# Interleaving the extra expert units among the fixed ones, with their weights gathered by indirect DMA from the GpSimd queue

A Trainium2 kernel in raw Bass, reviewed for correctness before it was run.

## The reference

~~~python
import jax, jax.numpy as jnp
from jax import lax
import numpy as np
D_MODEL = 1024
BATCH = 1
SEQ = 512
DEPTH = 1
CHUNK = 64
NORM_EPS = 1e-6
N_HEADS_A = 4
HEAD_DIM_A = 128
KEY_DIM_A = N_HEADS_A * HEAD_DIM_A
VAL_DIM_A = N_HEADS_A * HEAD_DIM_A
CONV_WIDTH = 4
CONV_DIM = 2 * KEY_DIM_A + VAL_DIM_A
N_Q_HEADS_B = 8
N_KV_HEADS_B = 2
GQA_GROUP = N_Q_HEADS_B // N_KV_HEADS_B
HEAD_DIM_B = 64
Q_DIM_B = N_Q_HEADS_B * HEAD_DIM_B
KV_DIM_B = N_KV_HEADS_B * HEAD_DIM_B
WINDOW = 128
WINDOW_CHUNKS = WINDOW // CHUNK
IN_PROJ_WIDTHS = (CONV_DIM, VAL_DIM_A, N_HEADS_A, N_HEADS_A, Q_DIM_B, KV_DIM_B, KV_DIM_B, D_MODEL, D_MODEL)
IN_PROJ_DIM = sum(IN_PROJ_WIDTHS)
N_EXPERT_GROUPS = 4
EXPERTS_PER_GROUP = 4
N_EXPERTS = N_EXPERT_GROUPS * EXPERTS_PER_GROUP
TOP_K_IN_GROUP = 2
D_FF_EXPERT = 256
kernel_name = "hybrid_deltanet_swa_hmoe_block"
def rms_norm(x, w):
    xf = x.astype(jnp.float32)
    y = xf * lax.rsqrt(jnp.mean(xf * xf, axis=-1, keepdims=True) + NORM_EPS)
    return (y * w.astype(jnp.float32)).astype(x.dtype)
def l2_normalize(x):
    xf = x.astype(jnp.float32)
    return (xf * lax.rsqrt(jnp.sum(xf * xf, axis=-1, keepdims=True) + NORM_EPS)).astype(x.dtype)
def causal_depthwise_conv(x, w):
    return lax.conv_general_dilated(
        x, w[:, None, :].astype(x.dtype), window_strides=(1,),
        padding=[(w.shape[0] - 1, 0)], dimension_numbers=('NWC', 'WIO', 'NWC'),
        feature_group_count=x.shape[-1])
def alibi_slopes(n_heads):
    return jnp.exp2(-8.0 * (jnp.arange(n_heads, dtype=jnp.float32) + 1.0) / n_heads)
def gated_delta_rule(q, k, v, g, beta):
    out_dtype = v.dtype
    f32 = jnp.float32
    b, s, h, dk = q.shape
    dv = v.shape[-1]
    nc = s // CHUNK
    def chunks(t):
        return t.astype(f32).reshape(b, nc, CHUNK, h, -1).transpose(0, 1, 3, 2, 4)
    q = chunks(q) * dk ** -0.5
    k = chunks(k)
    v = chunks(v)
    g = chunks(g[..., None])[..., 0]
    beta = chunks(beta[..., None])[..., 0]
    G = jnp.cumsum(g, axis=-1)
    idx = jnp.arange(CHUNK)
    causal = idx[:, None] >= idx[None, :]
    strict = idx[:, None] > idx[None, :]
    decay = jnp.exp(jnp.where(causal, G[..., :, None] - G[..., None, :], -jnp.inf))
    kk = jnp.einsum('bnhid,bnhjd->bnhij', k, k)
    a_mat = jnp.where(strict, beta[..., :, None] * kk * decay, 0.0) + jnp.eye(CHUNK, dtype=f32)
    rhs = jnp.concatenate([v * beta[..., None], k * (beta * jnp.exp(G))[..., None]], axis=-1)
    sol = lax.linalg.triangular_solve(a_mat, rhs, left_side=True, lower=True, unit_diagonal=True)
    u, w = sol[..., :dv], sol[..., dv:]
    qk = jnp.where(causal, jnp.einsum('bnhid,bnhjd->bnhij', q, k) * decay, 0.0)
    q_dec = q * jnp.exp(G)[..., None]
    k_dec = k * jnp.exp(G[..., -1:] - G)[..., None]
    chunk_decay = jnp.exp(G[..., -1])
    def step(state, inp):
        u_c, w_c, qk_c, qd_c, kd_c, cd_c = inp
        v_new = u_c - jnp.einsum('bhcd,bhde->bhce', w_c, state)
        o_c = jnp.einsum('bhcd,bhde->bhce', qd_c, state) + jnp.einsum('bhij,bhje->bhie', qk_c, v_new)
        state = state * cd_c[..., None, None] + jnp.einsum('bhcd,bhce->bhde', kd_c, v_new)
        return state, o_c
    xs = (jnp.moveaxis(u, 1, 0), jnp.moveaxis(w, 1, 0), jnp.moveaxis(qk, 1, 0),
          jnp.moveaxis(q_dec, 1, 0), jnp.moveaxis(k_dec, 1, 0), jnp.moveaxis(chunk_decay, 1, 0))
    state0 = jnp.zeros((b, h, dk, dv), f32)
    _, o = lax.scan(step, state0, xs)
    return o.transpose(1, 0, 3, 2, 4).reshape(b, s, h, dv).astype(out_dtype)
def sliding_window_attention(q, k, v, sinks):
    f32 = jnp.float32
    b, s = q.shape[:2]
    nc = s // CHUNK
    band_len = WINDOW_CHUNKS * CHUNK
    qc = q.reshape(b, nc, CHUNK, N_KV_HEADS_B, GQA_GROUP, HEAD_DIM_B)
    def band(t):
        tc = t.reshape(b, nc, CHUNK, N_KV_HEADS_B, HEAD_DIM_B)
        tp = jnp.pad(tc, ((0, 0), (WINDOW_CHUNKS - 1, 0), (0, 0), (0, 0), (0, 0)))
        return jnp.concatenate([tp[:, i:i + nc] for i in range(WINDOW_CHUNKS)], axis=2)
    kb, vb = band(k), band(v)
    scores = jnp.einsum('bnqhgd,bnkhd->bnhgqk', qc, kb).astype(f32) * HEAD_DIM_B ** -0.5
    q_pos = (WINDOW_CHUNKS - 1) * CHUNK + jnp.arange(CHUNK)
    k_pos = jnp.arange(band_len)
    dist = jnp.abs(q_pos[:, None] - k_pos[None, :]).astype(f32)
    slopes = alibi_slopes(N_Q_HEADS_B).reshape(N_KV_HEADS_B, GQA_GROUP)
    scores = scores - slopes[:, :, None, None] * dist
    key_chunk = jnp.arange(nc)[:, None] + k_pos[None, :] // CHUNK - (WINDOW_CHUNKS - 1)
    valid = key_chunk >= 0
    scores = jnp.where(valid[None, :, None, None, None, :], scores, -jnp.inf)
    sink = jnp.broadcast_to(sinks.astype(f32).reshape(N_KV_HEADS_B, GQA_GROUP, 1, 1),
                            scores.shape[:-1] + (1,))
    probs = jax.nn.softmax(jnp.concatenate([scores, sink], axis=-1), axis=-1)[..., :-1]
    out = jnp.einsum('bnhgqk,bnkhd->bnqhgd', probs.astype(v.dtype), vb)
    return out.reshape(b, s, Q_DIM_B)
def hierarchical_moe(h, w_rg, b_rg, w_re, b_re, w_gate, w_up, w_down):
    f32 = jnp.float32
    b, s, d = h.shape
    t = h.reshape(b * s, d)
    grp_prob = jax.nn.softmax((t @ w_rg).astype(f32) + b_rg.astype(f32), axis=-1)
    grp_p, grp_idx = lax.top_k(grp_prob, 1)
    exp_logits = ((t @ w_re).astype(f32) + b_re.astype(f32)).reshape(-1, N_EXPERT_GROUPS, EXPERTS_PER_GROUP)
    grp_onehot = jax.nn.one_hot(grp_idx[:, 0], N_EXPERT_GROUPS, dtype=f32)
    in_group = jnp.einsum('tg,tge->te', grp_onehot, exp_logits)
    top_logits, top_local = lax.top_k(in_group, TOP_K_IN_GROUP)
    weights = grp_p * jax.nn.softmax(top_logits, axis=-1)
    expert_id = grp_idx * EXPERTS_PER_GROUP + top_local
    combine = jnp.einsum('tk,tke->te', weights,
                         jax.nn.one_hot(expert_id, N_EXPERTS, dtype=f32)).astype(h.dtype)
    out = jnp.zeros_like(t)
    for gi in range(N_EXPERT_GROUPS):
        e = slice(gi * EXPERTS_PER_GROUP, (gi + 1) * EXPERTS_PER_GROUP)
        act = jax.nn.silu(jnp.einsum('td,edf->tef', t, w_gate[e])) * jnp.einsum('td,edf->tef', t, w_up[e])
        out = out + jnp.einsum('tef,efd->td', act * combine[:, e, None], w_down[e])
    return out.reshape(b, s, d)
def setup_inputs(seed: int = 0) -> dict:
    key = jax.random.key(seed)
    ks = jax.random.split(key, 20)
    f32 = jnp.float32
    L = DEPTH
    def dense(k, shape, fan_in):
        return jax.random.normal(k, shape, f32) * fan_in ** -0.5
    def gain(k, shape):
        return 1.0 + 0.02 * jax.random.normal(k, shape, f32)
    dt = jnp.exp(jax.random.uniform(ks[5], (L, N_HEADS_A), f32, jnp.log(1e-3), jnp.log(1e-1)))
    return {
        "x": jax.random.normal(ks[0], (BATCH, SEQ, D_MODEL), f32),
        "norm_mix_w": gain(ks[1], (L, D_MODEL)),
        "w_in": dense(ks[2], (L, D_MODEL, IN_PROJ_DIM), D_MODEL),
        "conv_w": dense(ks[3], (L, CONV_WIDTH, CONV_DIM), CONV_WIDTH),
        "a_log": jnp.log(jax.random.uniform(ks[4], (L, N_HEADS_A), f32, 1.0, 16.0)),
        "dt_bias": dt + jnp.log(-jnp.expm1(-dt)),
        "delta_norm_w": gain(ks[6], (L, HEAD_DIM_A)),
        "sinks": 0.5 * jax.random.normal(ks[7], (L, N_Q_HEADS_B), f32),
        "w_out_a": dense(ks[8], (L, VAL_DIM_A, D_MODEL), VAL_DIM_A),
        "w_out_b": dense(ks[9], (L, Q_DIM_B, D_MODEL), Q_DIM_B),
        "w_out": dense(ks[10], (L, D_MODEL, D_MODEL), D_MODEL),
        "norm_ffn_w": gain(ks[11], (L, D_MODEL)),
        "w_router_group": dense(ks[12], (L, D_MODEL, N_EXPERT_GROUPS), D_MODEL),
        "b_router_group": 0.01 * jax.random.normal(ks[13], (L, N_EXPERT_GROUPS), f32),
        "w_router_expert": dense(ks[14], (L, D_MODEL, N_EXPERTS), D_MODEL),
        "b_router_expert": 0.01 * jax.random.normal(ks[15], (L, N_EXPERTS), f32),
        "w_gate": dense(ks[16], (L, N_EXPERTS, D_MODEL, D_FF_EXPERT), D_MODEL),
        "w_up": dense(ks[17], (L, N_EXPERTS, D_MODEL, D_FF_EXPERT), D_MODEL),
        "w_down": dense(ks[18], (L, N_EXPERTS, D_FF_EXPERT, D_MODEL), D_FF_EXPERT),
        "norm_final_w": gain(ks[19], (D_MODEL,)),
    }
def reference(x, norm_mix_w, w_in, conv_w, a_log, dt_bias, delta_norm_w, sinks, w_out_a, w_out_b, w_out,
              norm_ffn_w, w_router_group, b_router_group, w_router_expert, b_router_expert,
              w_gate, w_up, w_down, norm_final_w):
    f32 = jnp.float32
    b, s, _ = x.shape
    split_points = np.cumsum(IN_PROJ_WIDTHS)[:-1].tolist()
    for layer in range(DEPTH):
        h = rms_norm(x, norm_mix_w[layer])
        proj = h @ w_in[layer]
        qkv_a, z_a, beta_a, alpha_a, q_b, k_b, v_b, gate_a, gate_b = jnp.split(proj, split_points, axis=-1)
        qkv_a = jax.nn.silu(causal_depthwise_conv(qkv_a, conv_w[layer]))
        q_a, k_a, v_a = jnp.split(qkv_a, [KEY_DIM_A, 2 * KEY_DIM_A], axis=-1)
        q_a = l2_normalize(q_a.reshape(b, s, N_HEADS_A, HEAD_DIM_A))
        k_a = l2_normalize(k_a.reshape(b, s, N_HEADS_A, HEAD_DIM_A))
        v_a = v_a.reshape(b, s, N_HEADS_A, HEAD_DIM_A)
        beta = jax.nn.sigmoid(beta_a.astype(f32))
        log_decay = -jnp.exp(a_log[layer].astype(f32)) * jax.nn.softplus(
            alpha_a.astype(f32) + dt_bias[layer].astype(f32))
        o_a = gated_delta_rule(q_a, k_a, v_a, log_decay, beta)
        o_a = rms_norm(o_a, delta_norm_w[layer]) * jax.nn.silu(z_a.reshape(b, s, N_HEADS_A, HEAD_DIM_A))
        y_a = o_a.reshape(b, s, VAL_DIM_A) @ w_out_a[layer]
        o_b = sliding_window_attention(q_b.reshape(b, s, N_Q_HEADS_B, HEAD_DIM_B),
                                       k_b.reshape(b, s, N_KV_HEADS_B, HEAD_DIM_B),
                                       v_b.reshape(b, s, N_KV_HEADS_B, HEAD_DIM_B),
                                       sinks[layer])
        y_b = o_b @ w_out_b[layer]
        merged = jax.nn.sigmoid(gate_a) * y_a + jax.nn.sigmoid(gate_b) * y_b
        x = x + merged @ w_out[layer]
        x = x + hierarchical_moe(rms_norm(x, norm_ffn_w[layer]), w_router_group[layer], b_router_group[layer],
                                 w_router_expert[layer], b_router_expert[layer],
                                 w_gate[layer], w_up[layer], w_down[layer])
    return rms_norm(x, norm_final_w)
_drawn_inputs = setup_inputs
def setup_inputs(seed=0):
    import zlib
    import numpy as np
    out = dict(_drawn_inputs(seed))
    spreads = {}
    factors = {'norm_mix_w': 2.678,
     'delta_norm_w': 12.297,
     'sinks': 64.0,
     'b_router_group': 54.081,
     'b_router_expert': 38.696,
     'norm_final_w': 8.067,
     'norm_ffn_w': 8.0}
    for name, (base, spread) in spreads.items():
        noise = np.random.default_rng([zlib.crc32(name.encode()), seed]).standard_normal(out[name].shape)
        drawn = base * np.exp(spread * noise) if base else spread * noise
        out[name] = __import__('jax').numpy.asarray(drawn.astype(out[name].dtype))
    for name, factor in factors.items():
        out[name] = (out[name] * factor).astype(out[name].dtype)
    return out
~~~

## The kernel before

This version passed the check below.

Parts that the change does not touch are left out, as marked.

~~~python
from contextlib import ExitStack
import numpy as np
import concourse.bass as bass
from concourse import mybir
F32 = mybir.dt.float32
F32R = mybir.dt.float32r
ALU = mybir.AluOpType
ACT = mybir.ActivationFunctionType
AX = mybir.AxisListType
P = 128
D = 1024
S = 512
KT = D // P
TT = S // P
CHUNK = 64
HA, DA = 4, 128
KEYS_A = HA * DA
CONV = 3 * KEYS_A
TAPS = 4
HB, DB = 8, 64
KVB = 2
GRP = HB // KVB
WIN = 3 * CHUNK
NG, EG = 4, 4
NE = NG * EG
FF = 256
EPS = 1e-6
NEG = -1.0e30
C_Z = CONV
C_BA = C_Z + KEYS_A
C_QB = C_BA + 2 * HA
C_KV = C_QB + HB * DB
C_GA = C_KV + 2 * KVB * DB
C_GB = C_GA + D
U = 2048
RING = 2
U_SIDE = 9
U_BRANCH = U_SIDE + 2 + 8
U_OUT = U_BRANCH + 4
UNITS_PRE = U_OUT + 4
ITEMS = 2 * U_SIDE
Z_ITEMS = KEYS_A // P
SIDE_ITEMS = 2 * (U_BRANCH - U_SIDE)
CONV_ITEMS = CONV // P
NORM_ITEMS = 2 * HA
KIND_G, KIND_U, KIND_D = 0, 1, 2
OVER = 2 * S // P - 1
UNITS = NE + OVER
EXPERT_RING = 8
UH = U // 2
BF16 = mybir.dt.bfloat16
I32 = mybir.dt.int32
EMPTY = 8192.0
def build(nc, a, out):
    ctx = ExitStack()
    cursor = [16512]
    def at(name, shape, dt, offset):
        return nc.alloc_sbuf_tensor_at(name, shape, dt, offset=offset)
    def region(nbytes):
        o = cursor[0]
        cursor[0] += (nbytes + 31) // 32 * 32
        return o
    def new(name, shape, dt=F32):
        return at(name, shape, dt, region(int(np.prod(shape[1:])) * 4))
    with ctx:
        def sem(name):
            return ctx.enter_context(nc.semaphore(name))
# ... lines 68 to 167 left out
        dpos = rt("extra_position_of_choice", [P, 2 * TT])
        zf = rt("extra_shifted", [P, OVER, 2 * TT])
        zq = rt("extra_rank", [P, OVER + 1, 2 * TT], BF16)
        past = rt("extra_past", [P, OVER, NE])
        pex = rt("extra_expert", [P, OVER])
        idf = rt("row_index_f", [P, 4, 2])
        assert rt_at[0] <= r_o + 4 * TT * D + 64, rt_at[0] - r_o
# ... lines 175 to 200 left out
        rw_raw = new("router_raw", [P, KT, NG + NE])
        prio = new("index_priority", [P, EG])
        before = new("earlier_tokens", [P, P])
        row_i = new("index_row_i", [P, P], I32)
        part_i = new("partition_i", [P, 1], I32)
        slot_n = new("extra_numbers", [P, OVER])
        slot_c = new("extra_offsets", [P, OVER])
        tile_n = new("unit_thresholds", [P, 3])
        upto = new("up_to_expert", [P, NE, NE])
        tokq = new("tile_code", [P, TT])
        idv = at("token_codes", [P, TT, NE, 4], BF16, region(TT * NE * 4 * 2))
        ovid = [at(f"extra_token_codes{k}", [P, TT, 4], BF16, region(TT * 4 * 2)) for k in range(2)]
        ue = new("extra_expert_i", [P, OVER], I32)
        ridx = new("row_index", [P, UNITS + 1, 2], I32)
        brg = new("router_bias", [P, NG + NE])
        row_rep = at("index_row_repeated", [P, P, 16], BF16, tri_at)
        assert cursor[0] <= 229368, cursor[0]
        ps = [ctx.enter_context(nc.psum_tensor(f"bank{i}", [P, S], F32)) for i in range(8)]
        x_in = [sem(f"x_in{t}") for t in range(TT)]
        small_in = sem("small_in")
        raw_in = [sem(f"raw_in{i}") for i in range(RING)]
        dve_step, act_step, pool_step = sem("dve_step"), sem("act_step"), sem("pool_step")
        consts = sem("consts_ready")
        eps_set = sem("eps_set")
        hi_done, lo_done = sem("w_hi_done"), sem("w_lo_done")
# ... lines 226 to 253 left out
        mg_ps, sg_done, mul_done = sem("merge_ps"), sem("gate_sigmoid"), sem("gate_product")
        mg_hi, mg_lo = sem("merged_hi_done"), sem("merged_lo_done")
        x2_in, out_used, y_done = sem("x_again"), sem("out_proj_ps"), sem("residual_done")
        ssq2, t_scaled, tt_ps, hf_act, hf_dve = sem("ssq2"), sem("ffn_scaled"), sem("ffn_F_ps"), sem("ffn_F_even"), sem("ffn_F_odd")
        lgf_ps, lgf_done, lg_ps = sem("router_F_ps"), sem("router_F_done"), sem("router_ps")
        gd_in, gd_out, ed_in, ed_out = (sem("group_arg"), sem("group_exp_done"), sem("pair_arg"), sem("pair_exp_done"))
        rows_out, route_consts = sem("ffn_rows_out"), sem("route_consts")
        sel_done, rank_ps, experts_known = sem("chosen_done"), sem("rank_ps"), sem("extra_experts_known")
        hot_done, ids_ps, ids_done = sem("rank_onehot_done"), sem("row_codes_ps"), sem("row_index_done")
        xg_in = [sem(f"unit_tokens_in{i}") for i in range(2)]
        ot_out = [sem(f"unit_rows_out{i}") for i in range(2)]
        eraw_in = [sem(f"ew_raw_in{i}") for i in range(EXPERT_RING)]
        ehi_done, elo_done = sem("ew_hi_done"), sem("ew_lo_done")
        xt_ps, xs_hi_done, xs_lo_done = sem("unit_in_ps"), sem("unit_in_hi_done"), sem("unit_in_lo_done")
        gu_ps, gsilu, hid_done, hidt_ps = sem("gate_up_ps"), sem("gate_silu_done"), sem("hidden_done"), sem("hidden_F_ps")
        hid_hi, hid_lo, dn_ps, ot_done = sem("hidden_hi_done"), sem("hidden_lo_done"), sem("down_ps"), sem("unit_out_done")
        pair_in = [sem(f"expert_rows_in{t}") for t in range(TT)]
        tok_added = sem("y_added")
        fin_done, stored = sem("final_done"), sem("stored")
        w_in = a["w_in"][0].rearrange("(k p) n -> p k n", p=P)
        def unit_sources(u):
            r = raw[u % RING][:, :].rearrange("p (k n) -> p k n", k=KT)
            if u < 6:
                return [(r, w_in[:, :, 256 * u:256 * (u + 1)])]
            if u < 8:
                q = w_in[:, :, C_QB:C_QB + HB * DB].rearrange("p k (g j c) -> p k j g c", g=KVB, j=GRP)
                return [(r[:, :, 128 * i + 64 * g:128 * i + 64 * g + 64], q[:, :, 2 * (u - 6) + i, g, :])
                        for i in range(2) for g in range(KVB)]
            if u < U_BRANCH:
                v = u - U_SIDE
                if v < 0:
                    o = C_KV
                elif v < 2:
                    o = C_Z + 256 * v
                else:
                    o = (C_GA, C_GB)[v % 2] + 256 * ((v - 2) // 2)
                return [(r, w_in[:, :, o:o + 256])]
            if u < U_OUT:
                cs = slice(256 * (u - U_BRANCH), 256 * (u - U_BRANCH + 1))
                return [(r[:, 0:4, :], a["w_out_a"][0].rearrange("(k p) n -> p k n", p=P)[:, :, cs]),
                        (r[:, 4:8, :], a["w_out_b"][0].rearrange("(k p) n -> p k n", p=P)[:, :, cs])]
            n_, kh = divmod(u - U_OUT, 2)
            return [(raw[u % RING][:, :].rearrange("p (k n) -> p k n", k=4),
                     a["w_out"][0].rearrange("(k p) n -> p k n", p=P)[:, 4 * kh:4 * kh + 4, 512 * n_:512 * (n_ + 1)])]
        def unit_dmas(u):
            return len(unit_sources(u))
        def raw_value(u):
            return 16 * sum(unit_dmas(v) for v in range(u % RING, u + 1, RING))
        def bc_mid(ap, n):
            return ap.unsqueeze(1).broadcast_to([ap.shape[0], n, ap.shape[1]])
        def bc_last(ap, n):
            return ap.unsqueeze(2).broadcast_to([ap.shape[0], ap.shape[1], n])
        def bank4(i):
            return ps[i][:, :].rearrange("p (h c) -> p h c", h=4)
        def side_bank(f):
            return ps[f % 2 + (6 if f < Z_ITEMS else 0)]
        def branch_bank(j, r):
            return ps[4 * ((j + 1) % 2) + r]
        def code_bank(b):
            return ps[5] if b % 2 else ps[7]
        def hid_bank(u):
            return ps[4][:, FF * (u % 2):FF * (u % 2) + FF].rearrange("p (f c) -> p f c", f=2)
        block = ctx.enter_context(nc.Block())
        def out_count(n_, kh, t=TT - 1):
            return (TT + 1) * n_ + (t + 2 if kh else 1)
        def wait_used(eng, v):
            if v < U_SIDE:
                eng.wait_ge(proj_ps, 2 * (v + 1))
            elif v < U_BRANCH:
                eng.wait_ge(side_ps, 2 * (v - U_SIDE + 1))
            elif v < U_OUT:
                eng.wait_ge(mg_ps, 4 * (v - U_BRANCH + 1))
            else:
                eng.wait_ge(out_used, out_count(*divmod(v - U_OUT, 2)))
        def place(kind, u, half=1):
            if kind == KIND_G:
                c = 3 * u - 2 if u > 1 else 2 * u
            elif kind == KIND_U:
                c = 3 * u if u > 1 else 2 * u + 1
            else:
                c = 3 * u + 5 if u < UNITS - 2 else 3 * UNITS - (UNITS - u)
            n = 2 * c + half
            return n % EXPERT_RING, n // EXPERT_RING + 1, n + 1
        def halves(gu, kind):
            return [gu[:, kind, KT // 2 * h:KT // 2 * (h + 1), :].rearrange("p k f -> p (k f)") for h in range(2)]
        h_rows = nc.dram_tensor("ffn_rows", (S, D), F32)
        o_rows = nc.dram_tensor("expert_rows_hbm", (2 * S, D), F32)
        w_gate_v = a["w_gate"][0].rearrange("e (p k) f -> e p (k f)", p=P)
        w_up_v = a["w_up"][0].rearrange("e (p k) f -> e p (k f)", p=P)
        w_down_v = a["w_down"][0].rearrange("e (f p) d -> e p f d", p=P)
        kv_ = lambda r: r[:, :].rearrange("p (k n) -> p k n", k=KT)
        def norms_at(i):
            behind = (6, 8, 10, 12, 13, 14, 15, 16)
            return [behind.index(i)] if i in behind else []
        @block.sync
        def _(sp):
            for t in range(TT):
                sp.dma_start(x[:, t, :], a["x"][0, t * P:(t + 1) * P, :]).then_inc(x_in[t], 16)
            sp.dma_start(rows[0:8, :], a["norm_mix_w"][0].rearrange("(k p) -> k p", p=P)).then_inc(small_in, 16)
            sp.dma_start(rows[8:56, :], a["conv_w"][0].rearrange("j (i p) -> (j i) p", p=P)).then_inc(small_in, 16)
            sp.dma_start(rows[56:57, :], a["delta_norm_w"]).then_inc(small_in, 16)
            sp.dma_start(ba_raw[:, :, :], w_in[:, :, C_BA:C_BA + 8]).then_inc(small_in, 16)
            sp.dma_start(dtb[:, :], a["dt_bias"].to_broadcast([P, HA])).then_inc(small_in, 16)
# ... lines 357 to 360 left out
            sp.dma_start(rw_raw[:, :, 0:NG], a["w_router_group"][0].rearrange("(p k) n -> p k n", k=KT)).then_inc(small_in, 16)
            sp.dma_start(rw_raw[:, :, NG:], a["w_router_expert"][0].rearrange("(p k) n -> p k n", k=KT)).then_inc(small_in, 16)
            for u in range(UNITS_PRE):
                if u >= RING:
                    sp.wait_ge(hi_done, u - RING + 1)
                    sp.wait_ge(lo_done, u - RING + 1)
                for dst, src in unit_sources(u):
                    sp.dma_start(dst, src).then_inc(raw_in[u % RING], 16)
            sp.wait_ge(mul_done, 16)
            sp.dma_start(y[:, :, :], a["x"][0].rearrange("(t p) d -> p t d", p=P)).then_inc(x2_in, 16)
            sp.dma_start(nfin[:, :], a["norm_final_w"].rearrange("(o d) -> o d", o=1).to_broadcast([P, D])).then_inc(x2_in, 16)
            sp.dma_start(nffn[:, :], a["norm_ffn_w"].to_broadcast([P, D])).then_inc(x2_in, 16)
            extra = {}
            def load(kind, u):
                if u < NE:
                    e = u
                else:
                    if u not in extra:
                        sp.wait_ge(experts_known, 1)
                        extra[u] = sp.value_load(ue[0:1, u - NE:u - NE + 1], min_val=0, max_val=NE - 1)
                    e = extra[u]
                for half in range(2):
                    slot, _, count = place(kind, u, half)
                    if count > EXPERT_RING:
                        sp.wait_ge(elo_done, count - EXPERT_RING)
                    src = (w_gate_v, w_up_v, w_down_v)[kind][e]
                    src = src[:, half, :] if kind == KIND_D else src[:, UH * half:UH * (half + 1)]
                    sp.dma_start(eraw[slot][:, :], src).then_inc(eraw_in[slot], 16)
            for u in range(2):
                load(KIND_G, u)
                load(KIND_U, u)
            for t in range(TT):
                sp.wait_ge(t_scaled, t + 1)
                sp.dma_start(h_rows[t * P:(t + 1) * P, :], tx[:, t, :, :].rearrange("p k c -> p (k c)")).then_inc(rows_out, 16)
            for u in range(1, UNITS - 1):
                load(KIND_G, u + 1)
                load(KIND_D, u - 1)
                load(KIND_U, u + 1)
            load(KIND_D, UNITS - 2)
            load(KIND_D, UNITS - 1)
            sp.wait_ge(ot_out[(UNITS - 2) % 2], 16 * ((UNITS - 2) // 2 + 1))
            sp.wait_ge(ot_out[(UNITS - 1) % 2], 16 * ((UNITS - 1) // 2 + 1))
            sp.wait_ge(gu_ps, UNITS)
            for t in range(TT):
                for k in range(2):
                    sp.dma_start(pair[k][:, t, :], o_rows[S * k + t * P:S * k + (t + 1) * P, :]).then_inc(pair_in[t], 16)
            for t in range(TT):
                sp.wait_ge(fin_done, t + 1)
# ... lines 409 to 411 left out
        def _(pool):
            n = [0]
            def link(ins):
                n[0] += 1
                ins.then_inc(pool_step, 1)
                pool.wait_ge(pool_step, n[0])
            nc.gpsimd.memset(ones[:, :], 1.0)
            nc.gpsimd.memset(blk[:, :], 0.0)
# ... lines 420 to 430 left out
            for l in range(6):
# ... lines 432 to 434 left out
                n[0] += 1
                pool.wait_ge(pool_step, n[0])
                link(nc.gpsimd.affine_select(out=m, in_=m, compare_op=ALU.is_ge, fill=0.0, base=0,
                                             pattern=[[-2 * b, P // (2 * b)], [0, 2 * b]], channel_multiplier=1))
# ... lines 439 to 444 left out
            nc.gpsimd.memset(wmask[64:128, 0:64], NEG).then_inc(dist_set, 1)
            pool.wait_ge(dist_set, 1)
            link(nc.gpsimd.memset(before[:, :], 1.0))
            link(nc.gpsimd.affine_select(out=before[:, :], in_=before[:, :], compare_op=ALU.is_gt, fill=0.0,
                                         base=0, pattern=[[1, P]], channel_multiplier=-1))
            link(nc.gpsimd.memset(upto[:, :, :], 1.0))
            link(nc.gpsimd.affine_select(out=upto[:, :, :], in_=upto[:, :, :], compare_op=ALU.is_ge, fill=0.0,
                                         base=0, pattern=[[1, NE], [-1, NE]], channel_multiplier=0))
            for i in range(OVER):
                link(nc.gpsimd.memset(slot_n[:, i:i + 1], float(i)))
                link(nc.gpsimd.memset(slot_c[:, i:i + 1], float(P * i + 256)))
            for i in range(3):
                link(nc.gpsimd.memset(tile_n[:, i:i + 1], float(P * (i + 1))))
            for t in range(TT):
                link(nc.gpsimd.memset(tokq[:, t:t + 1], EMPTY / P - t))
                link(nc.gpsimd.memset(idv[:, t, :, 1:2], EMPTY / P - t))
                for k in range(2):
                    link(nc.gpsimd.memset(ovid[k][:, t, 0:1], EMPTY / P - t - TT * k))
                    link(nc.gpsimd.memset(ovid[k][:, t, 1:2], EMPTY / P - t))
            link(nc.gpsimd.iota(part_i[:, :], pattern=[[0, 1]], base=0, channel_multiplier=1))
            nc.gpsimd.iota(row_i[:, :], pattern=[[1, P]], base=-255, channel_multiplier=0).then_inc(route_consts, 1)
            def fetch(u):
                pool.wait_ge(ids_done, 1 + (u // 4 if u < NE else 4 + (u - NE) // 2))
                if u >= 2:
                    pool.wait_ge(xt_ps, u - 1)
                nc.gpsimd.indirect_dma_start(
                    out=xg[u % 2][:, :], out_offset=None, in_=h_rows[:, :],
                    in_offset=bass.IndirectOffsetOnAxis(ap=ridx[:, u, 1:2], axis=0),
                    bounds_check=S - 1, oob_is_err=False).then_inc(xg_in[u % 2], 16)
            def spread(u):
                pool.wait_ge(ot_done, u + 1)
                nc.gpsimd.indirect_dma_start(
                    out=o_rows[:, :], out_offset=bass.IndirectOffsetOnAxis(ap=ridx[:, u, 0:1], axis=0),
                    in_=ot[u % 2][:, :], in_offset=None,
                    bounds_check=2 * S - 1, oob_is_err=False).then_inc(ot_out[u % 2], 16)
            pool.wait_ge(rows_out, 16 * TT)
            for u in range(3):
                fetch(u)
            for u in range(UNITS):
                if u + 3 < UNITS:
                    fetch(u + 3)
                spread(u)
        @block.scalar
        def _(act):
            n = [0]
            def link(ins):
                n[0] += 1
                ins.then_inc(act_step, 1)
                act.wait_ge(act_step, n[0])
            def split_hi(u):
                act.wait_ge(raw_in[u % RING], raw_value(u))
                if u >= RING:
                    wait_used(act, u - RING)
                act.activation(whi[u % RING][:, :], raw[u % RING][:, :], ACT.Copy).then_inc(hi_done, 1)
# ... lines 499 to 524 left out
            for i in range(ITEMS):
                act.wait_ge(proj_ps, i + 1)
                if i < CONV_ITEMS:
# ... lines 528 to 530 left out
                    act.activation(xpad[i % 2][:, 3:3 + S], ps[i % 2][:, :], ACT.Copy).then_inc(proj_evac, 1)
                elif i < 16:
                    act.activation(qb[:, i - 12, :], ps[i % 2][:, :], ACT.Copy).then_inc(proj_evac, 1)
                elif i == 16:
                    act.activation(kb[:, :], ps[i % 2][:, :], ACT.Copy).then_inc(proj_evac, 1)
                else:
# ... lines 537 to 635 left out
                split_hi(u)
            def split_expert(kind, u):
                if kind == KIND_D:
                    if u:
                        act.wait_ge(dn_ps, u)
                    dst = [dn_hi[:, h, :] for h in range(2)]
                else:
                    if u >= 2:
                        act.wait_ge(gu_ps, u - 1)
                    dst = halves(gu_hi[u % 2], kind)
                for half in range(2):
                    slot, arrived, _ = place(kind, u, half)
                    act.wait_ge(eraw_in[slot], 16 * arrived)
                    act.activation(dst[half], eraw[slot][:, :], ACT.Copy).then_inc(ehi_done, 1)
            split_expert(KIND_G, 0)
            split_expert(KIND_U, 0)
            for t in range(TT):
                act.wait_ge(y_done, 4 + t + 1)
                if t:
                    act.wait_ge(ssq2, t)
                act.activation(junk[:, :], y[:, t, :], ACT.Square, accum_out=ssq[:, t:t + 1]).then_inc(ssq2, 1)
            for k in range(0, KT, 2):
                act.wait_ge(tt_ps, k + 1)
                act.activation(hf[:, k, :], ps[0][:, :], ACT.Copy).then_inc(hf_act, 1)
            split_expert(KIND_G, 1)
            split_expert(KIND_U, 1)
            act.wait_ge(gd_in, 1)
            act.activation(gex[:, :, :], gex[:, :, :], ACT.Exp).then_inc(gd_out, 1)
# ... lines 664 to 678 left out
            split_in_hi(0)
            for u in range(UNITS + 1):
                if u:
                    act.wait_ge(gu_ps, u)
                    if u >= 2:
                        act.wait_ge(hid_done, u - 1)
                    act.activation(eg[:, :], ps[(u - 1) % 2][:, 0:FF], ACT.Silu).then_inc(gsilu, 1)
                if 0 < u < UNITS - 1:
                    split_expert(KIND_G, u + 1)
                if u >= 2:
                    unit_out(u - 2)
                if u + 1 < UNITS:
                    split_in_hi(u + 1)
                if u:
                    split_expert(KIND_D, u - 1)
                    act.wait_ge(hidt_ps, u)
                    act.activation(ea_hi[:, :, :], hid_bank(u - 1), ACT.Copy).then_inc(hid_hi, 1)
                if 0 < u < UNITS - 1:
                    split_expert(KIND_U, u + 1)
            unit_out(UNITS - 1)
            for t in range(TT):
# ... lines 700 to 704 left out
        def _(dve):
# ... lines 706 to 715 left out
            for t in range(TT):
                dve.wait_ge(ssq_done, t + 1)
                link(dve.reciprocal(rst[:, t:t + 1], rst[:, t:t + 1]))
                dve.tensor_scalar(x[:, t, :], x[:, t, :], rst[:, t:t + 1], None, ALU.mult).then_inc(x_scaled, 1)
            dve.wait_ge(rows_ps, 1)
            dve.tensor_copy(cols[:, :], ps[7][:, 0:57]).then_inc(cols_done, 1)
# ... lines 722 to 810 left out
            for a_ in range(2 * TT):
# ... lines 812 to 829 left out
                dve.tensor_tensor(ob_t[:, heads, :], ps[4][:, 0:GRP * DB].rearrange("p (h c) -> p h c", h=GRP),
                                  bc_last(den[v][:, :], DB), ALU.mult).then_inc(ob_ready, 1)
            out_lo(TT - 1)
            def rsqrt(v, y):
# ... lines 834 to 849 left out
            def row_source(m):
                dve.tensor_tensor(d_x[:, :, :], bc_mid(tri[:, :], HA), bc_last(gdt[:, m, :], P), ALU.mult).then_inc(rb_ready, 1)
            def beta_source(m):
                if m:
                    dve.wait_ge(oat_ps, m)
                dve.tensor_tensor(d_c[:, :, :], bc_mid(ident[:, :], HA), bc_last(bta[:, m, :], P), ALU.mult).then_inc(rb_ready, 1)
            def decay_arg(m):
                dve.wait_ge(rb_ps, 2 * m + 1)
# ... lines 858 to 864 left out
            for m in range(TT):
# ... lines 866 to 871 left out
                link(dve.tensor_tensor(d_x[:, :, :], d_lt[:, :, :], bc_mid(lvl[:, 0, :], HA), ALU.mult))
                dve.tensor_tensor(d_invT[:, :, :], bc_mid(ident[:, :], HA), d_x[:, :, :], ALU.subtract).then_inc(inv0, 1)
                for l in range(1, 6):
                    if l > 1:
                        dve.wait_ge(x_ps, 5 * m + l - 1)
                    dve.tensor_tensor(d_c[:, :, :], d_lt[:, :, :], bc_mid(lvl[:, l, :], HA), ALU.mult).then_inc(ct_done, 1)
                    if l == 1:
                        dve.wait_ge(kk_ps, 2 * m + 2)
# ... lines 880 to 888 left out
                    if l == 4:
                        dve.wait_ge(kv_ps, 2 * m + 2)
                        dve.tensor_tensor(d_v[:, :, :], bank4(7), bc_last(bta[:, m, :], P), ALU.mult).then_inc(kbv_done, 1)
                    if l == 5:
                        split_lo(U_SIDE + 4 + 2 * m)
# ... lines 894 to 914 left out
                rsqrt(osq[:, :], ors[:, :])
                dve.tensor_tensor(d_c[:, :, :], bank4(7), bc_last(ors[:, :], P), ALU.mult).then_inc(on_done, 1)
                if m + 1 < TT:
                    decay_arg(m + 1)
# ... lines 919 to 945 left out
            for u in range(UNITS_PRE - 2, UNITS_PRE):
                split_lo(u)
            def split_expert_lo(kind, u):
                for half in range(2):
                    slot, _, count = place(kind, u, half)
                    dve.wait_ge(ehi_done, count)
                    if kind == KIND_D:
                        dst, hi = dn_lo[:, half, :], dn_hi[:, half, :]
                    else:
                        dst, hi = halves(gu_lo[u % 2], kind)[half], halves(gu_hi[u % 2], kind)[half]
                    dve.tensor_tensor(dst, eraw[slot][:, :], hi.bitcast(F32), ALU.subtract).then_inc(elo_done, 1)
            dve.wait_ge(route_consts, 1)
            dve.wait_ge(oa_lo_done, TT)
            dve.tensor_copy(row_rep[:, :, :], bc_last(row_i[:, :], 16))
            dve.tensor_copy(idv[:, :, :, 2:3].rearrange("p t e o -> p (t e o)"), part_i[:, :].broadcast_to([P, TT * NE]))
            for k in range(2):
                dve.tensor_copy(ovid[k][:, :, 2:3].rearrange("p t o -> p (t o)"), part_i[:, :].broadcast_to([P, TT]))
            split_expert_lo(KIND_G, 0)
            split_expert_lo(KIND_U, 0)
            dve.wait_ge(x2_in, 48)
            for n_ in range(2):
                for t in range(TT):
                    dve.wait_ge(out_used, out_count(n_, 1, t))
                    o = y[:, t, 512 * n_:512 * (n_ + 1)]
                    dve.tensor_tensor(o, o, ps[4 * (1 - n_) + t][:, :], ALU.add).then_inc(y_done, 1)
            def token_rms(count):
                dve.wait_ge(ssq2, count)
                link(dve.tensor_scalar(ssq[:, :], ssq[:, :], 1.0 / D, EPS, ALU.mult, ALU.add))
                rsqrt(ssq[:, :], rst[:, :])
            token_rms(TT)
# ... lines 976 to 979 left out
            for k in range(1, KT, 2):
                dve.wait_ge(tt_ps, k + 1)
                dve.tensor_copy(hf[:, k, :], ps[1][:, :]).then_inc(hf_dve, 1)
            split_expert_lo(KIND_G, 1)
            split_expert_lo(KIND_U, 1)
            def one_hot(oh, v, vmax, key):
                link(dve.tensor_tensor(key, v, bc_last(vmax, EG), ALU.is_equal))
                link(dve.tensor_tensor(key, key, bc_mid(prio[:, :], TT), ALU.mult))
                link(dve.tensor_reduce(kmx[:, :], key, AX.X, ALU.max))
                link(dve.tensor_tensor(oh, key, bc_last(kmx[:, :], EG), ALU.is_equal))
            def over_experts(ap):
                return ap.unsqueeze(3).broadcast_to([P, TT, NG, EG])
            def over_groups(ap):
                return ap.unsqueeze(2).broadcast_to([P, TT, NG, EG])
            dve.wait_ge(lgf_ps, 1)
            dve.tensor_copy(lgf[:, :], ps[2][0:NG + NE, :]).then_inc(lgf_done, 1)
            dve.wait_ge(lg_ps, 1)
            link(dve.tensor_tensor(lg[:, :, :], ps[3][:, 0:TT * (NG + NE)].rearrange("p (t c) -> p t c", t=TT),
                                   bc_mid(brg[:, :], TT), ALU.add))
            gl = lg[:, :, 0:NG]
            link(dve.tensor_reduce(gmx[:, :], gl, AX.X, ALU.max))
            dve.tensor_tensor(gex[:, :, :], gl, bc_last(gmx[:, :], NG), ALU.subtract).then_inc(gd_in, 1)
            one_hot(goh[:, :, :], gl, gmx[:, :], gkey[:, :, :])
            link(dve.tensor_tensor(eprod[:, :, :, :], lg[:, :, NG:].rearrange("p t (g e) -> p t g e", g=NG),
# ... lines 1004 to 1021 left out
            rank = ps[6][:, 0:TT * NE]
            link(dve.tensor_scalar(qs[:, :], rank, 255.0, -255.0, ALU.min, ALU.add))
            link(dve.tensor_tensor(qm[:, :, :].rearrange("p e t -> p t e"), qs[:, :].rearrange("p (t e) -> p t e", t=TT),
                                   sel_f.rearrange("p (t e) -> p t e", t=TT), ALU.mult))
            def one_hots(b):
# ... lines 1027 to 1030 left out
                else:
                    col = zq[:, 2 * (b - 4):2 * (b - 4) + 2, :].rearrange("p i c -> p (i c)")
                dve.tensor_tensor(hot[b % 2][:, :, :], row_rep[:, :, :], bc_mid(col, P), ALU.is_equal).then_inc(hot_done, 1)
            def row_ids(b):
                u0, n_u = (4 * b, 4) if b < 4 else (NE + 2 * (b - 4), min(2, UNITS - NE - 2 * (b - 4)))
                dve.wait_ge(ids_ps, b + 1)
                codes = code_bank(b)[:, 3 * u0:3 * (u0 + n_u)].rearrange("p (u c) -> p u c", c=3)
                link(dve.tensor_scalar(idf[:, 0:n_u, :], codes[:, :, 0:2], -float(P), EMPTY, ALU.mult, ALU.add))
                dve.tensor_tensor(ridx[:, u0:u0 + n_u, :], idf[:, 0:n_u, :], codes[:, :, 2:3].broadcast_to([P, n_u, 2]),
                                  ALU.add).then_inc(ids_done, 1)
                dve.wait_ge(ids_done, b + 1)
            one_hots(0)
            one_hots(1)
# ... lines 1044 to 1051 left out
            dve.wait_ge(ed_out, 1)
            link(dve.tensor_scalar(w1[:, :], dif[:, :], 1.0, None, ALU.add))
            link(dve.reciprocal(w1[:, :], w1[:, :]))
            link(dve.tensor_tensor(w1[:, :], w1[:, :], gp[:, :], ALU.mult))
# ... lines 1056 to 1059 left out
                    dve.wait_ge(xs_hi_done, 2 * u + h + 1)
                    ins = dve.tensor_tensor(xs_lo[u % 2][:, 4 * h:4 * h + 4, :], bank4(2 + h),
                                            xs_hi[u % 2][:, 4 * h:4 * h + 4, :].bitcast(F32), ALU.subtract)
                ins.then_inc(xs_lo_done, 1)
            def extra_units():
                link(dve.tensor_copy(cnt[:, :], ps[6][:, TT * NE:TT * NE + NE]))
                link(dve.tensor_tensor(over[:, :, :], bc_last(cnt[:, :], 3), bc_mid(tile_n[:, :], NE), ALU.is_gt))
                link(dve.tensor_reduce(ovn[:, :], over[:, :, :], AX.X, ALU.add))
                link(dve.tensor_tensor(eprev[:, :, :], upto[:, :, :], bc_mid(ovn[:, :], NE), ALU.mult))
                link(dve.tensor_reduce(ends[:, :], eprev[:, :, :], AX.X, ALU.add))
                link(dve.tensor_tensor(past[:, :, :], bc_last(slot_n[:, :], NE), bc_mid(ends[:, :], OVER), ALU.is_ge))
                link(dve.tensor_reduce(pex[:, :], past[:, :, :], AX.X, ALU.add))
                dve.tensor_scalar(ue[:, :], pex[:, :], float(NE - 1), None, ALU.min).then_inc(experts_known, 1)
                link(dve.tensor_tensor(obase[:, :], ends[:, :], ovn[:, :], ALU.subtract))
                link(dve.tensor_scalar(obase[:, :], obase[:, :], float(P), 1.0 - P, ALU.mult, ALU.add))
                r3 = rank.rearrange("p (t e) -> p t e", t=TT)
                link(dve.tensor_tensor(hpos[:, :, :], r3, bc_mid(obase[:, :], TT), ALU.add))
                link(dve.scalar_tensor_tensor(fpos[:, :, :], r3, float(P), hpos[:, :, :], ALU.is_ge, ALU.mult))
                link(dve.tensor_tensor(dprod[:, :, :], sel12[:, :, :, :, :].rearrange("p k t g e -> p k (t g e)"),
                                       bc_mid(fpos[:, :, :].rearrange("p t e -> p (t e)"), 2), ALU.mult))
                link(dve.tensor_reduce(dpos[:, :], dprod[:, :, :].rearrange("p k (t e) -> p (k t) e", t=TT), AX.X, ALU.add))
                link(dve.tensor_tensor(zf[:, :, :], bc_mid(dpos[:, :], OVER), bc_last(slot_c[:, :], 2 * TT), ALU.subtract))
                link(dve.tensor_scalar(zq[:, 0:OVER, :], zf[:, :, :], -256.0, -56.0, ALU.max, ALU.min))
                for b in range(4, 8):
                    one_hots(b)
# ... lines 1085 to 1087 left out
            split_in_lo(0)
            dve.memset(zq[:, OVER:, :], 0.0)
            for u in range(UNITS + 1):
                if u:
                    dve.wait_ge(gsilu, u)
                    if u >= 3:
                        dve.wait_ge(hidt_ps, u - 2)
                    dve.tensor_tensor(ea[(u - 1) % 2][:, :], eg[:, :], ps[(u - 1) % 2][:, FF:], ALU.mult).then_inc(hid_done, 1)
                if 0 < u < UNITS - 1:
                    split_expert_lo(KIND_G, u + 1)
                if u + 1 < UNITS:
                    split_in_lo(u + 1)
                if u == 0:
                    extra_units()
                if u:
                    split_expert_lo(KIND_D, u - 1)
                    dve.wait_ge(hid_hi, u)
                    dve.tensor_tensor(ea_lo[:, :, :], hid_bank(u - 1), ea_hi[:, :, :].bitcast(F32),
                                      ALU.subtract).then_inc(hid_lo, 1)
                if 0 < u < UNITS - 1:
                    split_expert_lo(KIND_U, u + 1)
            for t in range(TT):
                dve.wait_ge(pair_in[t], 32)
# ... lines 1111 to 1118 left out
        def _(pe):
            def three(out_ap, lhs_hi, lhs_lo, rhs_hi, rhs_lo, first, last):
                pe.matmul(out_ap, lhs_hi, rhs_hi, start=first, stop=False)
                pe.matmul(out_ap, lhs_hi, rhs_lo, start=False, stop=False)
                return pe.matmul(out_ap, lhs_lo, rhs_hi, start=False, stop=last)
# ... lines 1124 to 1422 left out
            def down(u):
                pe.wait_ge(elo_done, place(KIND_D, u)[2])
                pe.wait_ge(hid_lo, u + 1)
                if u:
# ... lines 1427 to 1434 left out
            for u in range(UNITS):
                if u + 1 < UNITS:
                    unit_in(u + 1)
                pe.wait_ge(elo_done, place(KIND_U, u)[2])
                pe.wait_ge(xs_lo_done, u + 1)
                if u >= 2:
# ... lines 1441 to 1452 left out
_INS = ["x", "norm_mix_w", "w_in", "conv_w", "a_log", "dt_bias", "delta_norm_w", "sinks", "w_out_a", "w_out_b",
        "w_out", "norm_ffn_w", "w_router_group", "b_router_group", "w_router_expert", "b_router_expert",
        "w_gate", "w_up", "w_down", "norm_final_w"]
def kernel(**inputs):
# ... lines 1457 to 1460 left out
    for name in _INS:
        arr = np.ascontiguousarray(inputs[name])
        arrays[f"in_{name}"] = arr
        args[name] = nc.dram_tensor(f"in_{name}", arr.shape, mybir.dt.from_np(arr.dtype), kind="ExternalInput").ap()
    out = nc.dram_tensor("out_y", (1, S, D), F32, kind="ExternalOutput").ap()
# ... lines 1466 to 1469 left out
~~~

## The change

The 23 expert units now run in the order given by `SEQ`, so the seven extra units are spread among the sixteen fixed ones instead of following them. The extra units' weights are no longer loaded on the sync queue through an expert number held in a register. GpSimd gathers them row by row, using an int32 row table `wix` that the Vector engine builds as expert × 256 plus a per-partition base. Fixed loads stay on sync with the same eight-slot ring, and `LOADS` gives each load the arrival count its consumer waits for.

~~~diff
--- before.py
+++ after.py
@@ -45,8 +45,12 @@
 NORM_ITEMS = 2 * HA
 KIND_G, KIND_U, KIND_D = 0, 1, 2
 OVER = 2 * S // P - 1
 UNITS = NE + OVER
+SEQ = [0, 1, 2, 3]
+for _i in range(OVER - 1):
+    SEQ += [NE + _i, 4 + 2 * _i, 5 + 2 * _i]
+SEQ.append(UNITS - 1)
 EXPERT_RING = 8
 UH = U // 2
 BF16 = mybir.dt.bfloat16
 I32 = mybir.dt.int32
@@ -209,9 +213,10 @@
         upto = new("up_to_expert", [P, NE, NE])
         tokq = new("tile_code", [P, TT])
         idv = at("token_codes", [P, TT, NE, 4], BF16, region(TT * NE * 4 * 2))
         ovid = [at(f"extra_token_codes{k}", [P, TT, 4], BF16, region(TT * 4 * 2)) for k in range(2)]
-        ue = new("extra_expert_i", [P, OVER], I32)
+        wix = new("extra_weight_rows", [P, OVER, 4], I32)
+        wbase = new("weight_row_of_partition", [P, 4])
         ridx = new("row_index", [P, UNITS + 1, 2], I32)
         brg = new("router_bias", [P, NG + NE])
         row_rep = at("index_row_repeated", [P, P, 16], BF16, tri_at)
         assert cursor[0] <= 229368, cursor[0]
@@ -262,8 +267,9 @@
         hot_done, ids_ps, ids_done = sem("rank_onehot_done"), sem("row_codes_ps"), sem("row_index_done")
         xg_in = [sem(f"unit_tokens_in{i}") for i in range(2)]
         ot_out = [sem(f"unit_rows_out{i}") for i in range(2)]
         eraw_in = [sem(f"ew_raw_in{i}") for i in range(EXPERT_RING)]
+        extra_in = [sem(f"ew_extra_in{i}") for i in range(EXPERT_RING // 2)]
         ehi_done, elo_done = sem("ew_hi_done"), sem("ew_lo_done")
         xt_ps, xs_hi_done, xs_lo_done = sem("unit_in_ps"), sem("unit_in_hi_done"), sem("unit_in_lo_done")
         gu_ps, gsilu, hid_done, hidt_ps = sem("gate_up_ps"), sem("gate_silu_done"), sem("hidden_done"), sem("hidden_F_ps")
         hid_hi, hid_lo, dn_ps, ot_done = sem("hidden_hi_done"), sem("hidden_lo_done"), sem("down_ps"), sem("unit_out_done")
@@ -324,24 +330,41 @@
             elif v < U_OUT:
                 eng.wait_ge(mg_ps, 4 * (v - U_BRANCH + 1))
             else:
                 eng.wait_ge(out_used, out_count(*divmod(v - U_OUT, 2)))
+        LOADS = []
+        for c in range(3 * UNITS):
+            if c < 4:
+                owner = c // 2
+            elif c >= 3 * UNITS - 2:
+                owner = c - 2 * UNITS
+            else:
+                owner = ((c + 2) // 3, (c - 5) // 3, c // 3)[(c + 2) % 3]
+            for half in range(2):
+                n = 2 * c + half
+                LOADS.append((owner, n % EXPERT_RING))
+        LOADS = [sum(1 for o, r in LOADS[:i + 1] if r == LOADS[i][1] and (SEQ[o] < NE) == (SEQ[LOADS[i][0]] < NE))
+                 for i in range(len(LOADS))]
+        def raw_sem(u, slot):
+            return eraw_in[slot] if SEQ[u] < NE else extra_in[slot // 2]
         def place(kind, u, half=1):
             if kind == KIND_G:
                 c = 3 * u - 2 if u > 1 else 2 * u
             elif kind == KIND_U:
                 c = 3 * u if u > 1 else 2 * u + 1
             else:
                 c = 3 * u + 5 if u < UNITS - 2 else 3 * UNITS - (UNITS - u)
             n = 2 * c + half
-            return n % EXPERT_RING, n // EXPERT_RING + 1, n + 1
+            return n % EXPERT_RING, 16 * LOADS[n], n + 1
         def halves(gu, kind):
             return [gu[:, kind, KT // 2 * h:KT // 2 * (h + 1), :].rearrange("p k f -> p (k f)") for h in range(2)]
         h_rows = nc.dram_tensor("ffn_rows", (S, D), F32)
         o_rows = nc.dram_tensor("expert_rows_hbm", (2 * S, D), F32)
         w_gate_v = a["w_gate"][0].rearrange("e (p k) f -> e p (k f)", p=P)
         w_up_v = a["w_up"][0].rearrange("e (p k) f -> e p (k f)", p=P)
         w_down_v = a["w_down"][0].rearrange("e (f p) d -> e p f d", p=P)
+        weight_rows = [w.rearrange("e (r k) f -> (e r) (k f)", k=KT // 2) for w in (a["w_gate"][0], a["w_up"][0])]
+        weight_rows.append(a["w_down"][0].rearrange("e r d -> (e r) d"))
         kv_ = lambda r: r[:, :].rearrange("p (k n) -> p k n", k=KT)
         def norms_at(i):
             behind = (6, 8, 10, 12, 13, 14, 15, 16)
             return [behind.index(i)] if i in behind else []
@@ -369,22 +392,16 @@
             sp.wait_ge(mul_done, 16)
             sp.dma_start(y[:, :, :], a["x"][0].rearrange("(t p) d -> p t d", p=P)).then_inc(x2_in, 16)
             sp.dma_start(nfin[:, :], a["norm_final_w"].rearrange("(o d) -> o d", o=1).to_broadcast([P, D])).then_inc(x2_in, 16)
             sp.dma_start(nffn[:, :], a["norm_ffn_w"].to_broadcast([P, D])).then_inc(x2_in, 16)
-            extra = {}
             def load(kind, u):
-                if u < NE:
-                    e = u
-                else:
-                    if u not in extra:
-                        sp.wait_ge(experts_known, 1)
-                        extra[u] = sp.value_load(ue[0:1, u - NE:u - NE + 1], min_val=0, max_val=NE - 1)
-                    e = extra[u]
+                if SEQ[u] >= NE:
+                    return
                 for half in range(2):
                     slot, _, count = place(kind, u, half)
                     if count > EXPERT_RING:
                         sp.wait_ge(elo_done, count - EXPERT_RING)
-                    src = (w_gate_v, w_up_v, w_down_v)[kind][e]
+                    src = (w_gate_v, w_up_v, w_down_v)[kind][SEQ[u]]
                     src = src[:, half, :] if kind == KIND_D else src[:, UH * half:UH * (half + 1)]
                     sp.dma_start(eraw[slot][:, :], src).then_inc(eraw_in[slot], 16)
             for u in range(2):
                 load(KIND_G, u)
@@ -463,27 +480,46 @@
                     link(nc.gpsimd.memset(ovid[k][:, t, 1:2], EMPTY / P - t))
             link(nc.gpsimd.iota(part_i[:, :], pattern=[[0, 1]], base=0, channel_multiplier=1))
             nc.gpsimd.iota(row_i[:, :], pattern=[[1, P]], base=-255, channel_multiplier=0).then_inc(route_consts, 1)
             def fetch(u):
-                pool.wait_ge(ids_done, 1 + (u // 4 if u < NE else 4 + (u - NE) // 2))
+                c = SEQ[u]
+                pool.wait_ge(ids_done, 1 + (c // 4 if c < NE else 4 + (c - NE) // 2))
                 if u >= 2:
                     pool.wait_ge(xt_ps, u - 1)
                 nc.gpsimd.indirect_dma_start(
                     out=xg[u % 2][:, :], out_offset=None, in_=h_rows[:, :],
-                    in_offset=bass.IndirectOffsetOnAxis(ap=ridx[:, u, 1:2], axis=0),
+                    in_offset=bass.IndirectOffsetOnAxis(ap=ridx[:, c, 1:2], axis=0),
                     bounds_check=S - 1, oob_is_err=False).then_inc(xg_in[u % 2], 16)
+            def load_extra(kind, u):
+                if u >= UNITS or SEQ[u] < NE:
+                    return
+                x_ = SEQ[u] - NE
+                pool.wait_ge(experts_known, 1)
+                for half in range(2):
+                    slot, _, count = place(kind, u, half)
+                    pool.wait_ge(elo_done, count - EXPERT_RING)
+                    c = 2 * (kind == KIND_D) + half
+                    nc.gpsimd.indirect_dma_start(
+                        out=eraw[slot][:, :], out_offset=None, in_=weight_rows[kind],
+                        in_offset=bass.IndirectOffsetOnAxis(ap=wix[:, x_, c:c + 1], axis=0),
+                        bounds_check=2 * P * NE - 1, oob_is_err=False).then_inc(extra_in[slot // 2], 16)
             def spread(u):
                 pool.wait_ge(ot_done, u + 1)
                 nc.gpsimd.indirect_dma_start(
-                    out=o_rows[:, :], out_offset=bass.IndirectOffsetOnAxis(ap=ridx[:, u, 0:1], axis=0),
+                    out=o_rows[:, :], out_offset=bass.IndirectOffsetOnAxis(ap=ridx[:, SEQ[u], 0:1], axis=0),
                     in_=ot[u % 2][:, :], in_offset=None,
                     bounds_check=2 * S - 1, oob_is_err=False).then_inc(ot_out[u % 2], 16)
             pool.wait_ge(rows_out, 16 * TT)
             for u in range(3):
                 fetch(u)
             for u in range(UNITS):
                 if u + 3 < UNITS:
                     fetch(u + 3)
+                load_extra(KIND_G, u + 4)
+                load_extra(KIND_D, u + 2)
+                load_extra(KIND_U, u + 4)
+                if u == UNITS - 4:
+                    load_extra(KIND_D, UNITS - 1)
                 spread(u)
         @block.scalar
         def _(act):
             n = [0]
@@ -644,9 +680,9 @@
                         act.wait_ge(gu_ps, u - 1)
                     dst = halves(gu_hi[u % 2], kind)
                 for half in range(2):
                     slot, arrived, _ = place(kind, u, half)
-                    act.wait_ge(eraw_in[slot], 16 * arrived)
+                    act.wait_ge(raw_sem(u, slot), arrived)
                     act.activation(dst[half], eraw[slot][:, :], ACT.Copy).then_inc(ehi_done, 1)
             split_expert(KIND_G, 0)
             split_expert(KIND_U, 0)
             for t in range(TT):
@@ -959,8 +995,12 @@
             dve.tensor_copy(row_rep[:, :, :], bc_last(row_i[:, :], 16))
             dve.tensor_copy(idv[:, :, :, 2:3].rearrange("p t e o -> p (t e o)"), part_i[:, :].broadcast_to([P, TT * NE]))
             for k in range(2):
                 dve.tensor_copy(ovid[k][:, :, 2:3].rearrange("p t o -> p (t o)"), part_i[:, :].broadcast_to([P, TT]))
+            link(dve.tensor_copy(wbase[:, 2:3], part_i[:, :]))
+            dve.tensor_scalar(wbase[:, 0:1], wbase[:, 2:3], 2.0, None, ALU.mult)
+            dve.tensor_scalar(wbase[:, 1:2], wbase[:, 2:3], 2.0, 1.0, ALU.mult, ALU.add)
+            dve.tensor_scalar(wbase[:, 3:4], wbase[:, 2:3], float(P), None, ALU.add)
             split_expert_lo(KIND_G, 0)
             split_expert_lo(KIND_U, 0)
             dve.wait_ge(x2_in, 48)
             for n_ in range(2):
@@ -1068,9 +1108,10 @@
                 link(dve.tensor_tensor(eprev[:, :, :], upto[:, :, :], bc_mid(ovn[:, :], NE), ALU.mult))
                 link(dve.tensor_reduce(ends[:, :], eprev[:, :, :], AX.X, ALU.add))
                 link(dve.tensor_tensor(past[:, :, :], bc_last(slot_n[:, :], NE), bc_mid(ends[:, :], OVER), ALU.is_ge))
                 link(dve.tensor_reduce(pex[:, :], past[:, :, :], AX.X, ALU.add))
-                dve.tensor_scalar(ue[:, :], pex[:, :], float(NE - 1), None, ALU.min).then_inc(experts_known, 1)
+                dve.scalar_tensor_tensor(wix[:, :, :], bc_last(pex[:, :], 4), 2.0 * P, bc_mid(wbase[:, :], OVER),
+                                         ALU.mult, ALU.add).then_inc(experts_known, 1)
                 link(dve.tensor_tensor(obase[:, :], ends[:, :], ovn[:, :], ALU.subtract))
                 link(dve.tensor_scalar(obase[:, :], obase[:, :], float(P), 1.0 - P, ALU.mult, ALU.add))
                 r3 = rank.rearrange("p (t e) -> p t e", t=TT)
                 link(dve.tensor_tensor(hpos[:, :, :], r3, bc_mid(obase[:, :], TT), ALU.add))
~~~

## The check

The check is the build for the chip, then a run in the instruction-level simulator with its race detector on. The run must end, and the outputs must be finite and agree with the reference within bounds. The ways it can end:

A. it passes
B. a data race: two accesses to the same memory (SBUF, PSUM or DRAM) that nothing orders, a PSUM bank conflict among them
C. a semaphore race: a wait that different increments can meet, or an increment or clear that is not ordered with a wait and can change what the wait sees
D. deadlock or hang: instructions wait on each other for ever, whether the build finds the cycle, the simulator stops, or the run times out
E. NaN or inf turns up in an output or on the way
F. wrong values: finite, but they differ from the reference by more than the check allows
G. a read of memory that was never written or still holds another tile's data, or an access out of bounds
H. the build refuses the kernel: no space, an operand or instruction that the hardware rules do not allow, or a check of the builder such as low-precision accumulation
I. the chip stops the program with an error

## The review, before the run

**Load numbering.** `place` is unchanged in order: G0 U0 G1 U1, then G(u+1), D(u-1), U(u+1), ending with c=67 and 68 for D21 and D22. The `owner` formula agrees: c=4 gives unit 2, c=5 gives 0, c=6 gives 2, c=67 gives 21 and c=68 gives 22. `SEQ` has 4+18+1 = 23 entries, each code once. Safe.

**Row table.** A gate/up view row holds 4×256 elements, with 256 rows per expert. Partition p, half h of the old view is row 256e+2p+h. Down is 256e+128h+p. `wbase` holds 2p, 2p+1, p, p+128, and `c = 2 * (kind == KIND_D) + half` picks the right column. Values stay far below 2^24, so they are exact. An unused extra unit has `pex` = 16, so its indices start at 4096, above the bound 4095, and are skipped. The slot then keeps older finite weights, because every slot was filled before n=20. Safe.

**Ordering of `wix`.** DVE writes it and increments `experts_known`; Pool waits for 1. Safe.

**Slot reuse.** Both loaders wait `elo_done >= count - EXPERT_RING`, and `elo_done` still follows the c order. This guard holds only if each reader really waited for its own load.

**Deadlock.** In Pool trip u, the strictest wait is U(u+4), which needs the lo split of D(u+1), in DVE trip u+2. That needs `fetch(u+3)`, issued just before, and spreads no later than u-2. No cycle found.

**Arrival semaphores of the extra loads (least trust).** `raw_sem` returns `extra_in[slot // 2]`, so slots 2j and 2j+1 share one semaphore. Each half adds 16 to it. `LOADS` counts earlier loads with `r == LOADS[i][1]`, which is per slot, not per pair.

- The first case is G of position 4: c=10, n=20 and 21, slots 4 and 5, both on `extra_in[2]`.
- Both counts are 1, so ACT waits for 16 before half 0 and for 16 again before half 1. The pair brings the semaphore to 32.
- Pool issues both gathers with only an `elo_done` wait (14) between them, so both are in flight together.
- Half 1's completion can meet half 0's wait, and either can meet half 1's wait. A mix of partial engine increments can do so too.
- The next use of this pair is D of position 7 (c=26). Its waits are 32, already reached by the first pair, so `eraw[4]` and `eraw[5]` can be read before the gather lands.

The Trainium skill's DMA page ("Why a DMA increments its semaphore by 16 and not by 1") says that in-flight DMAs sharing a semaphore can fill each other's count, and asks for one semaphore per in-flight slot. The older code obeys this: `x_in`, `eraw_in` and `pair_in` are split, or waited on for their full total. With the shared semaphores, waits of 32 × count on both halves would be sound.

The same weakness leaves `eraw` reads unordered with the gather's writes. If the detector treats one queue's DMAs as ordered, the first report would be the memory race on slot 5. Otherwise the ambiguous wait comes first, since it precedes the read.

**Second doubt.** Trip 19 runs `load_extra(KIND_D, UNITS - 1)`, and trip 20 calls `load_extra(KIND_D, u + 2)` with u+2 = 22. D22 is therefore gathered twice into slots 0 and 1. The second copy has no wait on the readers of the first and adds another 32 to `extra_in[0]`. This is a later data race.

**Others.** `fetch` and `spread` index `ridx` by `SEQ[u]`, and the `ids_done` count uses the code, not the position. `wbase` columns written without `link` are followed by many linked DVE operations. SBUF grows by 128 bytes net under an assert whose slack is not visible, and four semaphores are added.

Chances: A 2%, B 29%, C 57%, D 3%, E 1%, F 2%, G 2%, H 4%, I 0%.

Forecast: C

## The result

The version failed with a semaphore race.

~~~text
SemaphoreRace: Activation (I-1723) waits for semaphore $234 ew_extra_in2 >= 16, which can be met by Pool (I-744) (incremented it to 16) and also by Pool (I-748) (incremented it to 32): on hardware the wait may pass after either.
~~~

## The repair

A later version passed the same check. Against the failing version:

~~~diff
--- before.py
+++ after.py
@@ -348,19 +348,19 @@
             return eraw_in[slot] if SEQ[u] < NE else extra_in[slot // 2]
         def place(kind, u, half=1):
             if kind == KIND_G:
                 c = 3 * u - 2 if u > 1 else 2 * u
             elif kind == KIND_U:
                 c = 3 * u if u > 1 else 2 * u + 1
             else:
                 c = 3 * u + 5 if u < UNITS - 2 else 3 * UNITS - (UNITS - u)
             n = 2 * c + half
-            return n % EXPERT_RING, 16 * LOADS[n], n + 1
+            return n % EXPERT_RING, (16 if SEQ[u] < NE else 32) * LOADS[n], n + 1
         def halves(gu, kind):
             return [gu[:, kind, KT // 2 * h:KT // 2 * (h + 1), :].rearrange("p k f -> p (k f)") for h in range(2)]
         h_rows = nc.dram_tensor("ffn_rows", (S, D), F32)
         o_rows = nc.dram_tensor("expert_rows_hbm", (2 * S, D), F32)
         w_gate_v = a["w_gate"][0].rearrange("e (p k) f -> e p (k f)", p=P)
         w_up_v = a["w_up"][0].rearrange("e (p k) f -> e p (k f)", p=P)
         w_down_v = a["w_down"][0].rearrange("e (f p) d -> e p f d", p=P)
         weight_rows = [w.rearrange("e (r k) f -> (e r) (k f)", k=KT // 2) for w in (a["w_gate"][0], a["w_up"][0])]
         weight_rows.append(a["w_down"][0].rearrange("e r d -> (e r) d"))
@@ -511,20 +511,18 @@
             pool.wait_ge(rows_out, 16 * TT)
             for u in range(3):
                 fetch(u)
             for u in range(UNITS):
                 if u + 3 < UNITS:
                     fetch(u + 3)
                 load_extra(KIND_G, u + 4)
                 load_extra(KIND_D, u + 2)
                 load_extra(KIND_U, u + 4)
-                if u == UNITS - 4:
-                    load_extra(KIND_D, UNITS - 1)
                 spread(u)
         @block.scalar
         def _(act):
             n = [0]
             def link(ins):
                 n[0] += 1
                 ins.then_inc(act_step, 1)
                 act.wait_ge(act_step, n[0])
             def split_hi(u):
~~~

## Which parts matter

Each of these was run through the same check:

- only the part of the repair at lines 357 to 357 (from `return n % EXPERT_RING, 16 * LOADS[n], n + 1`) of the failing version: failed with a data race ("RaceCondition: Single-core race (core 0) / WRITE(ew_raw0_125) without proper synchronization with prior op WRITE(ew_raw0_125) that updates ew_extra_in0 to 176, but this WRITE only waited on ew_extra_in0 >= 160. Both are SDMA packets (numbered per (queue, engine) ring, over the whole run, in the order their producers registered them): prior is packets on SWDGE queue 0 (qPoolDynamic) engines 0,1,2,3,4,5,6,7,8,9,10,11,12,13,14,15 (#82 on engine 0); current is packets on SWDGE queue 0 (qPoolDynamic) engines 0,1,2,3,4,5,6,7,8,9,10,11,12,13,14,15 (#85 on engin")
- only the part of the repair at lines 520 to 521 (from `if u == UNITS - 4:`) of the failing version: failed with a semaphore race, as before

## Why

**The fault.** The gathers of the extra weights signal a semaphore that two ring slots share: `return eraw_in[slot] if SEQ[u] < NE else extra_in[slot // 2]` and `.then_inc(extra_in[slot // 2], 16)`. The threshold is still counted for one slot. `LOADS` counts earlier loads with `r == LOADS[i][1]`, and `place` returns `16 * LOADS[n]`. Two DMAs add 32 per load, while the wait grows by 16.

**How the message comes about.** The first extra unit is at position 4, since `SEQ[4]` is `NE`. Its gate load has c = 3·4 − 2 = 10, so n = 20 and 21, slots 4 and 5, both on `extra_in[2]`. In trip 0 Pool runs `load_extra(KIND_G, u + 4)` and issues both gathers, with only the second half's `elo_done` wait (for 14) between them.

These two are the first increments of that semaphore, to 16 and to 32. Both slots have `LOADS` = 1, so `act.wait_ge(raw_sem(u, slot), arrived)` asks for 16 in both halves. The tool names exactly this: a wait for `ew_extra_in2 >= 16` that I-744 (to 16) and I-748 (to 32) can both meet. Both halves wait for the same value, so the message does not settle which of the two I-1723 is.

Later uses are weaker still. The next pair on `extra_in[2]` is the down load of position 7 (c = 26). It would wait for 32, which the first pair alone reaches.

**The repair.** `(16 if SEQ[u] < NE else 32) * LOADS[n]` makes both halves wait for the total of every pair so far. The two halves of a load always take slots 2j and 2j+1, so the per-slot count equals the per-pair count. A wait of 32 × count needs both gathers. The next pair on that semaphore cannot start until `elo_done` shows that the first half of the previous load in those slots has been consumed. This orders the reads behind the data; it does not merely quiet the check.

**The second fault.** Trip 19 (`u == UNITS - 4`) calls `load_extra(KIND_D, UNITS - 1)`, and trip 20 calls `load_extra(KIND_D, u + 2)` for the same position 22. With only the threshold repaired, the run fails with a data race on `ew_raw0_125`, and the numbers fit the double load.

The extra loads that use slots 0 and 1 are c = 12, 28, 44, 48, 64 and 68. The first five bring `ew_extra_in0` to 160. The first half of c = 68 brings it to 176. The repeated half waits for `elo_done` at 129, which reaches no further than the consumption of the first half of G of position 22 (c = 64, waited at 160). Hence "WRITE ... updates ew_extra_in0 to 176, but this WRITE only waited on ew_extra_in0 >= 160".

Removing `if u == UNITS - 4:` and its call cures that. The run with only this removal still fails with the semaphore race, so the reported message does not depend on the double load. Both parts are needed for a pass. The other lines of the change stand unaltered in the version that passed.

**Not settled.** No run shows what values the failing version would have produced.

## On a chip

The threshold fault could do harm on a chip: ACT could convert `eraw` slots before their gather had landed, and for later pairs the wait would already be met. This rests on the code and on the Trainium skill's page "DMA: Bandwidth & Descriptors", which reports stale data on trn2 when two DMAs in flight shared one semaphore; this kernel was not run on a chip. The duplicate gather copies the same rows into the same slots, so whether it would change a value is not shown.

## The review in hindsight

The review was right on the letter and on the place. The deciding step was to set the index of the semaphore against the index of the count: "`LOADS` counts earlier loads with `r == LOADS[i][1]`, which is per slot, not per pair." It then took the first extra load, c = 10, to slots 4 and 5 on `extra_in[2]`. That gave the semaphore, the wait of 16 and the two increments that the tool later printed.

Its proposed cure, "waits of 32 × count on both halves", is the one the repair uses. Its second doubt, that D22 is gathered twice in trips 19 and 20, was borne out by the run with only the threshold repaired. It described that danger through "the readers of the first", whereas the tool reported one write against the other.

One hedge turned out not to apply: "If the detector treats one queue's DMAs as ordered, the first report would be the memory race on slot 5." The data race printed by the partial run sets two writes on the same SWDGE queue against each other, so queue order alone does not satisfy this detector for two writes. Part of the 29% given to B may have rested on that branch.

## What to carry to other kernels

When several DMAs in flight share a semaphore, count increments by the semaphore's index, not by the buffer's. Check that each wait asks for the total of all increments, earlier ones included, that can have been issued on that semaphore by then, leaving out only those that are issued after a wait which shows the counted ones landed; where it cannot, consider a semaphore for each slot, and check that no two DMAs of one slot are in flight together. When loads move into a new issue loop, list every trip's call at the tail: a special case kept for the last item may repeat one that the regular trips already make. Repairing the first report can expose the next, as the partial run here did.
